# A change to a kernel

A Trainium2 kernel in Tile. Each change is traced through the code before it is run; then its result is given, and at the end why.

## The inputs

From the reference program:

~~~python
D_MODEL = 1024
BATCH = 1
SEQ = 1024
DEPTH = 2
N_MIXERS = 2
HG_HEADS = 8
HG_DK = D_MODEL // HG_HEADS
HG_DV = D_MODEL // HG_HEADS
HG_KDIM = HG_HEADS * HG_DK
HG_VDIM = HG_HEADS * HG_DV
HG_CHUNK = 64
N_HGRN = (DEPTH + 1) // 2
LRU_WIDTH = D_MODEL
LRU_BLOCKS = 4
LRU_BW = LRU_WIDTH // LRU_BLOCKS
CONV_WIDTH = 4
LRU_C = 8.0
N_LRU = DEPTH // 2
D_FF = ((8 * D_MODEL // 3 + 255) // 256) * 256
EPS = 1e-6
kernel_name = "hgrn2_rglru_interleaved_trunk"
_drawn_inputs = setup_inputs
def setup_inputs(seed: int = 0) -> dict:
    key = jax.random.key(seed)
    ks = jax.random.split(key, 24)
    f32 = jnp.float32
    D = D_MODEL
    def nrm(k, shape, fan_in):
        return jax.random.normal(k, shape, f32) * (fan_in ** -0.5)
    x = jax.random.normal(ks[0], (BATCH, SEQ, D), f32)
    norm_mix = 1.0 + 0.02 * jax.random.normal(ks[1], (DEPTH, D), f32)
    norm_ffn = 1.0 + 0.02 * jax.random.normal(ks[2], (DEPTH, D), f32)
    norm_final = 1.0 + 0.02 * jax.random.normal(ks[3], (D,), f32)
    hgrn_w_in = nrm(ks[4], (N_HGRN, D, 2 * HG_KDIM + 2 * HG_VDIM), D)
    hgrn_lb = 0.1 * jax.random.normal(ks[5], (N_HGRN + 1, HG_KDIM), f32)
    hgrn_norm = 1.0 + 0.02 * jax.random.normal(ks[6], (N_HGRN, HG_DV), f32)
    hgrn_w_out = nrm(ks[7], (N_HGRN, HG_VDIM, D), HG_VDIM)
    lru_w_in = nrm(ks[8], (N_LRU, D, 2 * LRU_WIDTH), D)
    lru_conv_w = nrm(ks[9], (N_LRU, CONV_WIDTH, LRU_WIDTH), CONV_WIDTH)
    lru_conv_b = 0.01 * jax.random.normal(ks[10], (N_LRU, LRU_WIDTH), f32)
    lru_wa = nrm(ks[11], (N_LRU, LRU_BLOCKS, LRU_BW, LRU_BW), LRU_BW)
    lru_ba = 0.01 * jax.random.normal(ks[12], (N_LRU, LRU_WIDTH), f32)
    lru_wx = nrm(ks[13], (N_LRU, LRU_BLOCKS, LRU_BW, LRU_BW), LRU_BW)
    lru_bx = 0.01 * jax.random.normal(ks[14], (N_LRU, LRU_WIDTH), f32)
    a0 = jax.random.uniform(ks[15], (N_LRU, LRU_WIDTH), f32, 0.9, 0.999)
    s = a0 ** (1.0 / LRU_C)
    lru_lambda = jnp.log(s) - jnp.log1p(-s)
    lru_w_out = nrm(ks[16], (N_LRU, LRU_WIDTH, D), LRU_WIDTH)
    ffn_w_in = nrm(ks[17], (DEPTH, D, 2 * D_FF), D)
    ffn_w_out = nrm(ks[18], (DEPTH, D_FF, D), D_FF)
    return {"x": x, "norm_mix": norm_mix, "norm_ffn": norm_ffn, "norm_final": norm_final,
            "hgrn_w_in": hgrn_w_in, "hgrn_lb": hgrn_lb, "hgrn_norm": hgrn_norm, "hgrn_w_out": hgrn_w_out,
            "lru_w_in": lru_w_in, "lru_conv_w": lru_conv_w, "lru_conv_b": lru_conv_b,
            "lru_wa": lru_wa, "lru_ba": lru_ba, "lru_wx": lru_wx, "lru_bx": lru_bx,
            "lru_lambda": lru_lambda, "lru_w_out": lru_w_out,
            "ffn_w_in": ffn_w_in, "ffn_w_out": ffn_w_out}
def setup_inputs(seed=0):
    import zlib
    import numpy as np
    out = dict(_drawn_inputs(seed))
    spreads = {}
    factors = {'norm_ffn': 2.933,
     'norm_final': 27.164,
     'hgrn_lb': 6.736,
     'hgrn_norm': 4.136,
     'lru_ba': 200.0,
     'lru_bx': 64.0,
     'lru_conv_b': 8.0,
     'lru_wa': 3.044}
    for name, (base, spread) in spreads.items():
        noise = np.random.default_rng([zlib.crc32(name.encode()), seed]).standard_normal(out[name].shape)
        drawn = base * np.exp(spread * noise) if base else spread * noise
        out[name] = __import__('jax').numpy.asarray(drawn.astype(out[name].dtype))
    for name, factor in factors.items():
        out[name] = (out[name] * factor).astype(out[name].dtype)
    return out
~~~

## The kernel

This version passes the check below.

~~~python
import math
from contextlib import ExitStack
import concourse.bass as bass
import concourse.tile as tile
from concourse import mybir
from concourse.masks import make_identity
from concourse._compat import with_exitstack
F32 = mybir.dt.float32
F32R = mybir.dt.float32r
I32 = mybir.dt.int32
U8 = mybir.dt.uint8
AF = mybir.ActivationFunctionType
ALU = mybir.AluOpType
P = 128
H = 512
EPS = 1e-6
GELU_C = 0.7978845608028654
N_ST, N_BC, N_OUT = 7000.0, 3000.0, 1500.0
G_LV, G_PK, G_PU, G_PO, LAG = 1300.0, 1000.0, 1500.0, 5500.0, 1000.0
@with_exitstack
def tile_trunk(
    ctx: ExitStack,
    tc: tile.TileContext,
    x: bass.AP,
    norm_mix: bass.AP,
    norm_ffn: bass.AP,
    norm_final: bass.AP,
    hgrn_w_in: bass.AP,
    hgrn_lb: bass.AP,
    hgrn_norm: bass.AP,
    hgrn_w_out: bass.AP,
    lru_w_in: bass.AP,
    lru_conv_w: bass.AP,
    lru_conv_b: bass.AP,
    lru_wa: bass.AP,
    lru_ba: bass.AP,
    lru_wx: bass.AP,
    lru_bx: bass.AP,
    lru_lambda: bass.AP,
    lru_w_out: bass.AP,
    ffn_w_in: bass.AP,
    ffn_w_out: bass.AP,
    out: bass.AP,
    stop: int = 99,
):
    nc = tc.nc
    _, S, D = x.shape
    KT = D // P
    NHALF = S // H
    CPH = H // P
    DFF = ffn_w_out.shape[1]
    NH = hgrn_w_in.shape[2] // (4 * P)
    NB = lru_wa.shape[1]
    cp = ctx.enter_context(tc.tile_pool(name="const", bufs=1))
    sp = ctx.enter_context(tc.tile_pool(name="work", bufs=2))
    ps = ctx.enter_context(tc.tile_pool(name="psum", bufs=8, space=bass.MemoryType.PSUM))
    dp = ctx.enter_context(tc.tile_pool(name="spill", bufs=1, space=bass.MemoryType.DRAM))
    keep = tc.keep_in_program_order
    fix = [True]
    def ordered(f):
        def g(*args, **kwargs):
            ins = f(*args, **kwargs)
            return keep(ins) if fix[0] else ins
        return g
    tt = ordered(nc.vector.tensor_tensor)
    ts = ordered(nc.vector.tensor_scalar)
    stt = ordered(nc.vector.scalar_tensor_tensor)
    vcopy = ordered(nc.vector.tensor_copy)
    act = ordered(nc.scalar.activation)
    dma = ordered(nc.sync.dma_start)
    mm = nc.tensor.matmul
    BUFS = {"slab": 57, "raw": 6, "whi": 6, "wlo": 6, "F": 1}
    def t2k(tag, name, dtype=F32):
        return sp.tile([P, H], dtype, tag=tag, name=name, bufs=BUFS.get(tag, 2))
    def slab(name, dtype=F32):
        return t2k("slab", name, dtype)
    def psb(name):
        return ps.tile([P, H], F32, tag="p", name=name, bufs=8)
    def pe(ins):
        return keep(ins)
    ident = cp.tile([P, P], F32, name="ident")
    make_identity(nc, ident[:])
    ones = cp.tile([P, P], F32, name="ones")
    nc.vector.memset(ones[:], 1.0)
    identi = cp.tile([P, P], U8, name="identi")
    nc.vector.tensor_copy(identi[:], ident[:])
    masks = {}
    for m in (1, 2, 4, 8, 16, 32):
        mf = t2k("D", f"mf{m}")[:, :P]
        nc.gpsimd.memset(mf, 0.0)
        v = mf.rearrange("p (b h m) -> p b h m", h=2, m=m)[:, :, 1, :]
        nc.gpsimd.memset(v, 1.0)
        nb = P // (2 * m)
        nc.gpsimd.affine_select(
            out=v, in_=v, pattern=[[-2 * m, nb], [0, m]], compare_op=ALU.is_ge, fill=0.0, base=0, channel_multiplier=1
        )
        nc.gpsimd.affine_select(
            out=v, in_=v, pattern=[[2 * m, nb], [0, m]], compare_op=ALU.is_ge, fill=0.0, base=m - 1, channel_multiplier=-1
        )
        mi = cp.tile([P, P], U8, name=f"mask{m}")
        nc.gpsimd.tensor_copy(mi[:], mf)
        masks[m] = mi
    xT = [cp.tile([P, S], F32, name=f"xT{d}") for d in range(KT)]
    def half_of(d, half):
        return xT[d][:, half * H : (half + 1) * H]
    ss0 = [cp.tile([P, CPH, 2], F32, name=f"ss0_{half}") for half in range(NHALF)]
    xr = {}
    def load_x(half):
        for j in range(D // H):
            for i in range(CPH):
                t0 = half * H + i * P
                xr[half, i, j] = slab(f"xr{half}_{i}_{j}")
                dma(xr[half, i, j][:], x[0, t0 : t0 + P, j * H : (j + 1) * H])
    def turn_x(half, ds, copy):
        for d in ds:
            pt = psb(f"ptx{half}_{d}")
            dj = (d * P) % H
            for i in range(CPH):
                pe(nc.tensor.transpose(pt[:, i * P : (i + 1) * P], xr[half, i, d * P // H][:, dj : dj + P], ident[:]))
            copy(half_of(d, half), pt[:])
    def square_x(half, i, j):
        junk = t2k("A", f"junk{half}_{i}_{j}")
        act(junk[:], xr[half, i, j][:], AF.Square, accum_out=ss0[half][:, i, j : j + 1])
    def factors_x(half):
        st = sp.tile([P, CPH], F32, tag="st0", name=f"st0_{half}")
        tt(st[:], ss0[half][:, :, 0], ss0[half][:, :, 1], ALU.add)
        return rsqrt(f"n0{half}", st[:], 1.0 / D, CPH)
    def split(name, src, tag="slab", lo_engine=None):
        hi = t2k({"slab": "slab", "w": "whi"}[tag], f"hi_{name}", F32R)
        lo = t2k({"slab": "slab", "w": "wlo"}[tag], f"lo_{name}", F32R)
        act(hi[:], src, AF.Copy)
        (lo_engine.tensor_tensor if lo_engine else tt)(lo[:], src, hi[:], ALU.subtract)
        return hi, lo
    def load(name, src):
        raw = t2k("raw", f"raw_{name}")
        w = raw[:]
        if len(src.shape) == 3:
            w = w.rearrange("p (k f) -> p k f", k=src.shape[1])
        dma(w, src)
        return raw[:]
    def w_cols(name, w, c0, tag="w", lo_engine=None):
        src = w[:, c0 : c0 + P].rearrange("(k p) f -> p k f", p=P)
        raws = [load(f"{name}_{j}", src[:, 4 * j : 4 * j + 4, :]) for j in range(KT // 4)]
        res = []
        for j, raw in enumerate(raws):
            hi, lo = split(f"{name}_{j}", raw, tag, lo_engine)
            res += [(hi[:, k * P : (k + 1) * P], lo[:, k * P : (k + 1) * P]) for k in range(4)]
        return res
    def w_row(name, w, r, lo_engine=None, tag="w"):
        raws = [load(f"{name}_{j}", w[r : r + P, j * H : (j + 1) * H]) for j in range(D // H)]
        res = []
        for j, raw in enumerate(raws):
            hi, lo = split(f"{name}_{j}", raw, tag, lo_engine)
            res += [(hi[:, k * P : (k + 1) * P], lo[:, k * P : (k + 1) * P]) for k in range(4)]
        return res
    clock = [0.0]
    jobs, cores = [], []
    def step(c):
        try:
            c[1] = clock[0] + next(c[0])
        except StopIteration:
            (cores if c in cores else jobs).remove(c)
    def tick(ns):
        clock[0] += ns
        for c in jobs[:]:
            if c[1] <= clock[0]:
                step(c)
        for c in cores[:2]:
            if c[1] <= clock[0] and (c is cores[0] or cores[0][2]["tail"]):
                step(c)
    def start(gen):
        c = [gen, clock[0]]
        jobs.append(c)
        return c
    def finish(c):
        while c in jobs:
            step(c)
    def gemm(pt, ops, first=True, last=True, skip=False, ns=648):
        n = len(ops)
        for i, ((wh, wl), (xh, xl)) in enumerate(ops):
            st = (first and i == 0, last and i == n - 1)
            pe(mm(pt, wh, xh, start=st[0], stop=False, skip_group_check=skip))
            pe(mm(pt, wh, xl, start=False, stop=False, skip_group_check=skip))
            pe(mm(pt, wl, xh, start=False, stop=st[1], skip_group_check=skip))
            tick(ns)
    def rsqrt(name, src, scale, n):
        m = sp.tile([P, n], F32, tag="rs_m", name=f"rm_{name}")
        ts(m[:], src, scale, EPS, ALU.mult, ALU.add)
        yi = sp.tile([P, n], I32, tag="rs_i", name=f"ri_{name}")
        ts(yi[:], m[:].bitcast(I32), -0.5, 1597463007.0, ALU.mult, ALU.add)
        y = yi[:].bitcast(F32)
        for it in range(3):
            a = sp.tile([P, n], F32, tag="rs_a", name=f"ra_{name}_{it}")
            yn = sp.tile([P, n], F32, tag="rs_y", name=f"ry_{name}_{it}")
            tt(a[:], y, y, ALU.mult)
            stt(a[:], a[:], -0.5, m[:], ALU.mult, ALU.mult)
            stt(yn[:], a[:], 1.5, y, ALU.add, ALU.mult)
            y = yn[:]
        return y
    def norm_stats(name, half):
        acc = t2k("u", f"acc_{name}")
        act(acc[:], half_of(0, half), AF.Square)
        for d in range(1, KT):
            sq = t2k("A", f"sq_{name}_{d}")
            act(sq[:], half_of(d, half), AF.Square)
            tt(acc[:], acc[:], sq[:], ALU.add)
        yield N_ST
        st = psb(f"st_{name}")
        for i in range(CPH):
            pe(mm(st[:, i : i + 1], acc[:, i * P : (i + 1) * P], ones[:, 0:1], start=True, stop=True))
        return rsqrt(name, st[:, :CPH], 1.0 / D, CPH)
    def row_scale(name, rs):
        dg = sp.tile([P, CPH, P], F32, tag="slab", name=f"dg_{name}", bufs=BUFS["slab"])
        tt(
            dg[:],
            ident[:].unsqueeze(1).to_broadcast([P, CPH, P]),
            rs.unsqueeze(2).to_broadcast([P, CPH, P]),
            ALU.mult,
        )
        yield N_BC
        bc = psb(f"bc_{name}")
        for i in range(CPH):
            pe(mm(bc[:, i * P : (i + 1) * P], ones[:], dg[:, i, :], start=True, stop=True))
        return bc
    hn = {}
    def norm_half(name, wname, wi, half, rs=None):
        nm = f"{name}{half}"
        if rs is None:
            rs = yield from norm_stats(nm, half)
        bc = yield from row_scale(nm, rs)
        hn[half] = []
        for d in range(KT):
            h = slab(f"hf_{nm}_{d}")
            stt(h[:], half_of(d, half), pc(wname, wi * KT + d), bc[:], ALU.mult, ALU.mult)
            hi, lo = split(f"hn_{nm}_{d}", h[:], lo_engine=nc.gpsimd if d % 2 else None)
            hn[half].append((hi[:], lo[:]))
            yield 0.0
    sops = {}
    def norm_strassen(name, wname, wi, half):
        nm = f"{name}{half}"
        rs = yield from norm_stats(nm, half)
        bc = yield from row_scale(nm, rs)
        K2 = KT // 2
        def normed(d):
            h = slab(f"hs_{nm}_{d}")
            stt(h[:], half_of(d, half), pc(wname, wi * KT + d), bc[:], ALU.mult, ALU.mult)
            return h
        if half == 0:
            sops["f"] = []
            for d in range(KT):
                h = normed(d)
                sops["f"].append(h)
                key = "11" if d < K2 else "21"
                sops.setdefault(key, []).append(split(f"b_{nm}_{d}", h[:], lo_engine=nc.gpsimd if d % 2 else None))
            return
        b11, b21 = sops["f"][:K2], sops["f"][K2:]
        pool = nc.gpsimd.tensor_tensor
        def part(key, j, src, on_pool):
            sops.setdefault(key, []).append(split(f"{key}_{nm}_{j}", src[:], lo_engine=nc.gpsimd if on_pool else None))
        b12, t = [], []
        for j in range(K2):
            t.append(normed(K2 + j))
            part("22", j, t[j], False)
        for j in range(K2):
            b12.append(normed(j))
            tt(t[j][:], t[j][:], b12[j][:], ALU.subtract)
            part("t3", j, t[j], False)
        for j in range(K2):
            tt(t[j][:], t[j][:], b11[j][:], ALU.add)
            part("t2", j, t[j], False)
            pool(b11[j][:], b12[j][:], b11[j][:], ALU.subtract)
            pool(b21[j][:], t[j][:], b21[j][:], ALU.subtract)
        for j in range(K2):
            part("t1", j, b11[j], False)
        for j in range(K2):
            part("t4", j, b21[j], False)
    def hn_ops(ws, half):
        return list(zip(ws, hn[half]))
    def add_x(d, half, po):
        xs = half_of(d, half)
        tt(xs, xs, po[:], ALU.add)
    rates = []
    def lower_bounds():
        lbm, lb0, lb1, omlb = small("lbm"), small("lb0"), small("lb1"), small("omlb")
        tt(lbm[:], pcs("lb", 0, KT), pcs("lb", KT, KT), ALU.max)
        tt(lb0[:], pcs("lb", 0, KT), lbm[:], ALU.subtract)
        tt(lb1[:], pcs("lb", KT, KT), lbm[:], ALU.subtract)
        act(lb0[:], lb0[:], AF.Exp)
        act(lb1[:], lb1[:], AF.Exp)
        tt(lb0[:], lb0[:], lb1[:], ALU.add)
        nc.vector.reciprocal(lb0[:], lb0[:])
        tt(omlb[:], lb1[:], lb0[:], ALU.mult)
        return omlb
    def hgrn(norms, after):
        w_in, w_out = hgrn_w_in[0], hgrn_w_out[0]
        KD = NH * P
        omlb = lower_bounds()
        ats = [sp.tile([P, CPH, P], F32, tag="slab", name=f"at{i}", bufs=BUFS["slab"]) for i in range(2)]
        for a in ats:
            nc.gpsimd.memset(a[:], 0.0)
        n_at = [0]
        state = {}
        def core(h, half, hd, qt, ft, kt, gt, vt, sink, flags):
            nm = f"{h}_{half}"
            ct = lambda a, c: a[:, c * P : (c + 1) * P]
            at = ats[n_at[0] % 2]
            n_at[0] += 1
            lv = psb(f"lv0_{nm}")
            for c in range(CPH):
                pe(mm(ct(lv, c), ct(kt, c), ct(qt, c), start=True, stop=True))
            nc.vector.copy_predicated(
                at[:], identi[:].unsqueeze(1).to_broadcast([P, CPH, P]), lv[:].rearrange("p (c t) -> p c t", t=P)
            )
            qp = t2k("D", f"qp_{nm}")
            tt(qp[:], qt[:], ft[:], ALU.mult)
            yield G_LV
            Tt = t2k("F", f"T_{nm}")
            T, off, m = ft[:], 0, 1
            while m < P:
                lv = psb(f"lv{m}_{nm}")
                if m < 64:
                    second = lambda a: a.rearrange("p (b h m) -> p b h m", h=2, m=m)[:, :, 1, :]
                    lvc = lambda c: lv[:, c * 64 : (c + 1) * 64]
                    for c in range(CPH):
                        pe(
                            mm(
                                lvc(c).rearrange("p (b m) -> p b m", m=m),
                                ct(kt, c),
                                second(ct(qp, c)),
                                start=True,
                                stop=True,
                            )
                        )
                    sel = at[:].rearrange("p c (b h m) -> p c b h m", h=2, m=m)[:, :, :, 1, :]
                    msk = second(masks[m][:]).unsqueeze(1).to_broadcast([P, CPH, P // (2 * m), m])
                else:
                    for c in range(CPH):
                        pe(
                            mm(
                                lv[0:64, c * 64 : (c + 1) * 64],
                                kt[:, c * P : c * P + 64],
                                qp[:, c * P + 64 : (c + 1) * P],
                                start=True,
                                stop=True,
                            )
                        )
                n2 = H // (2 * m)
                Tv = T.rearrange("p (n h) -> p n h", h=2)
                qv = qp[:].rearrange("p (n h m) -> p n h m", h=2, m=m)[:, :, 1, :]
                kv = kt[:].rearrange("p (n h m) -> p n h m", h=2, m=m)[:, :, 0, :]
                tt(kv, kv, Tv[:, :, 1:2].to_broadcast([P, n2, m]), ALU.mult)
                tt(qv, qv, Tv[:, :, 0:1].to_broadcast([P, n2, m]), ALU.mult)
                Tn = Tt[:, off : off + n2]
                off += n2
                tt(Tn, Tv[:, :, 0], Tv[:, :, 1], ALU.mult)
                if m < 64:
                    nc.vector.copy_predicated(
                        sel, msk, lv[:, : CPH * 64].rearrange("p (c b m) -> p c b m", c=CPH, m=m)
                    )
                else:
                    nc.scalar.copy(at[0:64, :, 64:P], lv[0:64, : CPH * 64].rearrange("p (c t) -> p c t", t=64))
                T, m = Tn, 2 * m
                yield G_LV
            pk = psb(f"pk_{nm}")
            for c in range(CPH):
                pe(nc.tensor.transpose(ct(pk, c), ct(kt, c), ident[:]))
            kT = slab(f"kT_{nm}")
            act(kT[:], pk[:], AF.Copy)
            yield G_PK
            pu = psb(f"pu_{nm}")
            vs = lambda c: vt[c // 2][:, (c % 2) * 2 * P + hd * P : (c % 2) * 2 * P + (hd + 1) * P]
            Ss = [state.get(h)]
            St = slab(f"S_{nm}")
            for c in range(CPH):
                pe(mm(ct(pu, c), ct(kT, c), vs(c), start=True, stop=True))
            for c in range(CPH):
                if half == NHALF - 1 and c == CPH - 1:
                    continue
                S1 = ct(St, c)
                if Ss[-1] is None:
                    nc.vector.tensor_copy(S1, ct(pu, c))
                else:
                    stt(S1, Ss[-1], T[:, c : c + 1], ct(pu, c), ALU.mult, ALU.add)
                Ss.append(S1)
            state[h] = Ss[-1]
            yield G_PU
            po = psb(f"po_{nm}")
            for c in range(CPH):
                pe(mm(ct(po, c), at[:, c, :], vs(c), start=True, stop=Ss[c] is None))
                if Ss[c] is not None:
                    pe(mm(ct(po, c), ct(qp, c), Ss[c], start=False, stop=True))
            sq = t2k("A", f"osq_{nm}")
            act(sq[:], po[:], AF.Square)
            ss = sp.tile([P, CPH], F32, tag="ss", name=f"ss_{nm}")
            nc.vector.tensor_reduce(
                ss[:], sq[:].rearrange("p (c v) -> p c v", v=P), mybir.AxisListType.X, ALU.add
            )
            rs = rsqrt(f"o{nm}", ss[:], 1.0 / P, CPH)
            on = slab(f"on_{nm}")
            tt(
                on[:].rearrange("p (c v) -> p c v", v=P),
                po[:].rearrange("p (c v) -> p c v", v=P),
                rs.unsqueeze(2).to_broadcast([P, CPH, P]),
                ALU.mult,
            )
            flags["tail"] = True
            yield G_PO
            pt = psb(f"pt_{nm}")
            for c in range(CPH):
                pe(nc.tensor.transpose(ct(pt, c), ct(on, c), ident[:]))
            og = t2k("B", f"og_{nm}")
            stt(og[:], pt[:], pc("hn", 0), gt[:], ALU.mult, ALU.mult)
            sink[half] = split(f"o{nm}", og[:])
        def silu_from(o, name, pt):
            sg = t2k("A", f"sg_{name}")
            act(sg[:], pt[:], AF.Sigmoid)
            tt(o[:], sg[:], pt[:], ALU.mult)
            return o
        def drain(n=0):
            while len(cores) > n:
                step(cores[0])
        def drain_tail(n=0):
            for c in cores[: max(len(cores) - n, 0)]:
                while c in cores and not c[2]["tail"]:
                    step(c)
        def value_weights(hp):
            c0 = 2 * KD + hp * 2 * P
            wv = []
            src = w_in[:, c0 : c0 + 2 * P].rearrange("(k p) f -> p k f", p=P)
            raws = [load(f"v{hp}_{j}", src[:, 2 * j : 2 * j + 2, :]) for j in range(KT // 2)]
            for j, raw in enumerate(raws):
                hi, lo = split(f"v{hp}_{j}", raw, "w", None if hp else nc.gpsimd)
                wv += [(hi[:, k * 2 * P : (k + 1) * 2 * P], lo[:, k * 2 * P : (k + 1) * 2 * P]) for k in range(2)]
            return wv
        def values_start(wv, side):
            pvs = [psb(f"pv_0_0_{c2}") for c2 in range(CPH // 2)]
            for k in range(KT):
                side(k)
                (xh, xl), (wh, wl) = hn[0][k], wv[k]
                for c in range(CPH):
                    t = slice(c * P, (c + 1) * P)
                    o = pvs[c // 2][:, (c % 2) * 2 * P : (c % 2 + 1) * 2 * P]
                    pe(mm(o, xh[:, t], wh, start=k == 0 and c % 2 == 0, stop=False, skip_group_check=True))
                    pe(mm(o, xh[:, t], wl, start=False, stop=False, skip_group_check=True))
                    pe(mm(o, xl[:, t], wh, start=False, stop=k == KT - 1, skip_group_check=True))
            vt = []
            for c2 in range(CPH // 2):
                vt.append(slab(f"vt_0_0_{c2}"))
                act(vt[-1][:], pvs[c2][:], AF.Copy)
            return vt
        def values(hp, half, wv):
            vt = []
            for c2 in range(CPH // 2):
                pv = psb(f"pv_{hp}_{half}_{c2}")
                for cc in range(2):
                    t = slice((2 * c2 + cc) * P, (2 * c2 + cc + 1) * P)
                    ops = [((xh[:, t], xl[:, t]), w) for (xh, xl), w in zip(hn[half], wv)]
                    gemm(pv[:, cc * 2 * P : (cc + 1) * 2 * P], ops, ns=327)
                if c2 == 0 and hp:
                    drain_tail(1 - half)
                vt.append(slab(f"vt_{hp}_{half}_{c2}"))
                act(vt[-1][:], pv[:], AF.Copy)
            return vt
        def unit(h, half, hd, ws, vt, sink):
            wf, wq, wg = ws
            nm = f"{h}_{half}"
            pf = psb(f"pf_{nm}")
            gemm(pf[:], hn_ops(wf, half))
            drain_tail(1)
            kt = slab(f"k_{nm}")
            ft = t2k("E", f"f_{nm}")
            act(kt[:], pf[:], AF.Sigmoid, scale=-1.0)
            ts(kt[:], kt[:], omlb[:, h : h + 1], None, ALU.mult)
            ts(ft[:], kt[:], -1.0, 1.0, ALU.mult, ALU.add)
            pq = psb(f"pq_{nm}")
            gemm(pq[:], hn_ops(wq, half))
            qt = silu_from(t2k("B", f"q_{nm}"), f"q{nm}", pq)
            pg = psb(f"pg_{nm}")
            gemm(pg[:], hn_ops(wg, half))
            drain(1)
            gt = silu_from(slab(f"g_{nm}"), f"g{nm}", pg)
            flags = {"tail": False}
            cores.append([core(h, half, hd, qt, ft, kt, gt, vt, sink, flags), clock[0] + LAG, flags])
        def out_w(hp, j, tag="w"):
            res = []
            for h in (2 * hp, 2 * hp + 1):
                hi, lo = split(f"ho{h}_{j}", load(f"ho{h}_{j}", w_out[h * P : (h + 1) * P, j * H : (j + 1) * H]), tag)
                res.append((hi, lo))
            return res
        def out_pair(hp, j, ws, halves=range(NHALF)):
            sk = sinks[2 * hp : 2 * hp + 2]
            for i in range(H // P):
                d, q = j * H // P + i, slice(i * P, (i + 1) * P)
                for hf in halves:
                    while cores and any(hf not in t for t in sk):
                        step(cores[0])
                    po = psb(f"ho_{hp}_{d}_{hf}")
                    gemm(po[:], [((w[0][:, q], w[1][:, q]), (t[hf][0][:], t[hf][1][:])) for w, t in zip(ws, sk)])
                    add_x(d, hf, po)
        sinks = []
        for h in range(NH):
            if h == 2:
                rates.extend(decay_rates())
            hp, hd = h // 2, h % 2
            sink = {}
            sinks.append(sink)
            if hd == 0:
                wv = value_weights(hp)
                if h == 0:
                    vts = [values_start(wv, norms[0])]
                    n1 = norms[1]()
                else:
                    vts = [values(hp, half, wv) for half in range(NHALF)]
            ws = [
                w_cols(f"{n}{h}", w_in, c0 + h * P, "slab" if h == 0 and c0 != KD else "w")
                for n, c0 in (("f", KD), ("q", 0), ("g", 3 * KD))
            ]
            fix[0] = False
            unit(h, 0, hd, ws, vts[0], sink)
            if h == 0:
                finish(n1)
                vts.append(values(hp, 1, wv))
            unit(h, 1, hd, ws, vts[1], sink)
            if hd == 0 and 0 < h < NH - 2:
                for j in range(D // H):
                    out_pair(hp - 1, j, out_w(hp - 1, j))
        last = [
            (hp, j, out_w(hp, j, tag)) for hp, tag in ((NH // 2 - 2, "w"), (NH // 2 - 1, "slab")) for j in range(D // H)
        ]
        for args in last:
            out_pair(*args, [0])
        n0 = start(after(0))
        for args in last:
            out_pair(*args, [1])
        drain()
        return [n0, start(after(1))]
    def decay_rates():
        sw, sden, ssq, sser = small("sw"), small("sden"), small("ssq"), small("sser")
        nhz, ncz = small("nhz"), small("ncz")
        lam = pcs("lam", 0, KT)
        keep(act(sw[:], lam, AF.Abs))
        act(sw[:], sw[:], AF.Exp, scale=-1.0)
        keep(ts(sden[:], sw[:], 2.0, None, ALU.add))
        nc.vector.reciprocal(sden[:], sden[:])
        tt(sw[:], sw[:], sden[:], ALU.mult)
        tt(ssq[:], sw[:], sw[:], ALU.mult)
        ts(sser[:], ssq[:], 1.0 / 17, 1.0 / 15, ALU.mult, ALU.add)
        for n in (13, 11, 9, 7, 5, 3, 1):
            tt(sser[:], sser[:], ssq[:], ALU.mult)
            ts(sser[:], sser[:], 1.0 / n, None, ALU.add)
        tt(sser[:], sser[:], sw[:], ALU.mult)
        ts(sw[:], lam, -1.0, 0.0, ALU.mult, ALU.max)
        stt(sw[:], sser[:], 2.0, sw[:], ALU.mult, ALU.add)
        ts(nhz[:], sw[:], 4.0, None, ALU.mult)
        ts(ncz[:], sw[:], -8.0, None, ALU.mult)
        return nhz, ncz
    def lru(norms, after):
        w_in, w_out = lru_w_in[0], lru_w_out[0]
        TB = lru_wa.shape[2] // P
        W = NB * TB * P
        tails, carry = {}, {}
        nhz, ncz = rates
        def conv_half(n, half, ws):
            res = []
            for i in range(TB):
                c = n * TB + i
                nm = f"{c}_{half}"
                pu = psb(f"pu_{nm}")
                gemm(pu[:], hn_ops(ws[i], half))
                uc = slab(f"uc_{nm}")
                act(uc[:], pu[:], AF.Identity, bias=pc("cb", c), scale=pc("cw", 3 * KT + c))
                for s in (1, 2, 3):
                    w = pc("cw", (3 - s) * KT + c)
                    stt(uc[:, s:H], pu[:, 0 : H - s], w, uc[:, s:H], ALU.mult, ALU.add)
                    if half:
                        stt(uc[:, 0:s], tails[c][:, 3 - s : 3], w, uc[:, 0:s], ALU.mult, ALU.add)
                if half + 1 < NHALF:
                    tails[c] = sp.tile([P, 3], F32, tag="tail", name=f"tail_{nm}")
                    nc.vector.tensor_copy(tails[c][:], pu[:, H - 3 : H])
                res.append((uc, split(f"uc{nm}", uc[:])))
            return res
        def conv_w(n):
            return [w_cols(f"u{n * TB + i}", w_in, W + (n * TB + i) * P, "w", nc.gpsimd) for i in range(TB)]
        def gelu_w(c):
            return w_cols(f"y{c}", w_in, c * P, "w", nc.gpsimd)
        def gelu2(c, half, wy):
            nm = f"{c}_{half}"
            py = psb(f"py_{nm}")
            gemm(py[:], hn_ops(wy, half))
            y2 = slab(f"y2_{nm}")
            act(y2[:], py[:], AF.Square, scale=math.sqrt(0.044715))
            stt(y2[:], y2[:], 1.0, py[:], ALU.add, ALU.mult)
            act(y2[:], y2[:], AF.Tanh, scale=GELU_C)
            stt(y2[:], y2[:], 1.0, py[:], ALU.add, ALU.mult)
            return y2
        def recur(n, ucs, y2s, res, hold):
            wab = []
            for gname, w in (("a", lru_wa[0]), ("x", lru_wx[0])):
                raw = load(f"{gname}{n}", w[n].rearrange("(k p) f -> p k f", p=P))
                wab.append(split(f"{gname}{n}", raw, "w", nc.gpsimd))
            for half in range(NHALF):
                gates, ths = [], []
                for i in range(TB):
                    c = n * TB + i
                    nm = f"{c}_{half}"
                    for gi, bname in enumerate(("ba", "bx")):
                        pg = psb(f"pg{gi}_{nm}")
                        wh, wl = wab[gi]
                        cols = [slice((k * TB + i) * P, (k * TB + i + 1) * P) for k in range(TB)]
                        us = [ucs[half][k][1] for k in range(TB)]
                        gemm(
                            pg[:],
                            [((wh[:, q], wl[:, q]), (u[0][:], u[1][:])) for q, u in zip(cols, us)],
                        )
                        g = t2k("E" if gi else "B", f"gt{gi}_{nm}")
                        keep(act(g[:], pg[:], AF.Sigmoid, bias=pc(bname, c)))
                        gates.append(g)
                for i in range(TB):
                    c = n * TB + i
                    ths.append(t2k("D", f"th_{c}_{half}"))
                    keep(act(ths[i][:], gates[2 * i][:], AF.Tanh, scale=nhz[:, c : c + 1]))
                for i in range(TB):
                    c = n * TB + i
                    r, th = gates[2 * i], ths[i]
                    keep(act(r[:], r[:], AF.Exp, scale=ncz[:, c : c + 1]))
                    stt(th[:], r[:], 1.0, th[:], ALU.add, ALU.mult)
                    ts(r[:], th[:], -1.0, 1.0, ALU.mult, ALU.add)
                    stt(th[:], r[:], 1.0, th[:], ALU.add, ALU.mult)
                for i in range(TB):
                    c = n * TB + i
                    nm = f"{c}_{half}"
                    r, ig, th = gates[2 * i], gates[2 * i + 1], ths[i]
                    uc = ucs[half][i][0]
                    keep(act(th[:], th[:], AF.Sqrt))
                    nc.gpsimd.tensor_tensor(ig[:], ig[:], uc[:], ALU.mult)
                    tt(th[:], th[:], ig[:], ALU.mult)
                    hs = t2k("A", f"hs_{nm}")
                    nc.vector.tensor_tensor_scan(
                        hs[:], r[:], th[:], carry[c][:] if half else 0.0, ALU.mult, ALU.add
                    )
                    if half + 1 < NHALF:
                        carry[c] = sp.tile([P, 1], F32, tag="carry", name=f"carry_{nm}")
                        nc.vector.tensor_copy(carry[c][:], hs[:, H - 1 : H])
                    hold[i, half] = hs
                    if (i, half) in y2s:
                        mixed(n, i, half, y2s, res, hold)
                yield half
        def mixed(n, i, half, y2s, res, hold):
            y2 = y2s[i, half]
            stt(y2[:], hold[i, half][:], 0.5, y2[:], ALU.mult, ALU.mult)
            res[i, half] = split(f"my{n * TB + i}_{half}", y2[:])
        def project(n, my, ws, halves=range(NHALF)):
            for d in range(KT):
                for hf in halves:
                    po = psb(f"po_l{n}_{d}_{hf}")
                    ms = [my[i, hf] for i in range(len(ws))]
                    gemm(po[:], [(w[d], (m[0][:], m[1][:])) for w, m in zip(ws, ms)])
                    add_x(d, hf, po)
        def project_w(n, tag="w"):
            return [w_row(f"lo{n}_{i}", w_out, (n * TB + i) * P, nc.gpsimd, tag) for i in range(TB)]
        finish(norms[0])
        prev = None
        for n in range(NB):
            wu = conv_w(n)
            ucs = [conv_half(n, 0, wu)]
            y2s = {}
            c0 = n * TB
            if n == 0:
                wy = gelu_w(c0)
                y2s[0, 0] = gelu2(c0, 0, wy)
                finish(norms[1])
                ucs.append(conv_half(n, 1, wu))
                y2s[0, 1] = gelu2(c0, 1, wy)
            else:
                ucs.append(conv_half(n, 1, wu))
                wy = gelu_w(c0)
                for half in range(NHALF):
                    y2s[0, half] = gelu2(c0, half, wy)
                if n < NB - 1:
                    ws = project_w(n - 1)
                    project(n - 1, prev, ws, [0])
                    project(n - 1, prev, ws, [1])
            if n == NB - 1:
                wl = project_w(n, "slab")
            my, hold = {}, {}
            wys = {}
            for half in recur(n, ucs, y2s, my, hold):
                for i in range(1, TB):
                    wys[i] = wys.get(i) or gelu_w(c0 + i)
                    y2s[i, half] = gelu2(c0 + i, half, wys[i])
                    mixed(n, i, half, y2s, my, hold)
            if n < NB - 1:
                prev = my
        ws = project_w(NB - 2)
        project(NB - 2, prev, ws, [0])
        project(NB - 1, my, wl, [0])
        n0 = start(after(0))
        project(NB - 2, prev, ws, [1])
        project(NB - 1, my, wl, [1])
        return [n0, start(after(1))]
    def ffn(l, norms, after):
        w_in, w_out = ffn_w_in[l], ffn_w_out[l]
        NF = DFF // P
        K2 = KT // 2
        hd = [dp.tile([P, S], F32, name=f"hd{l}_{f}") for f in range(NF)]
        add = nc.gpsimd.tensor_tensor
        def products(pts, name, srcs, op, first=True):
            ws = [split(f"{name}_{i}", src, "w") for i, src in enumerate(srcs)]
            for k in range(K2):
                q = slice(k * P, (k + 1) * P)
                for pt, (hi, lo) in zip(pts, ws):
                    xh, xl = sops[op][k]
                    gemm(pt[:], [((hi[:, q], lo[:, q]), (xh[:], xl[:]))], first and k == 0, True, True)
        def product(pt, name, src, op, first=True):
            products([pt], name, [src], op, first)
        def quarter(f, up, j):
            src = w_in[j * D // 2 : (j + 1) * D // 2, up * DFF + f * P : up * DFF + (f + 1) * P]
            return load(f"fi{l}_{f}_{up}_{j}", src.rearrange("(k p) f -> p k f", p=P))
        def begin(f):
            nm = f"{l}_{f}"
            a11, a12 = quarter(f, 0, 0), quarter(f, 0, 1)
            pa, pb = psb(f"pa_{nm}"), psb(f"pb_{nm}")
            product(pa, f"a11_{nm}", a11, "11")
            product(pb, f"a12_{nm}", a12, "21")
            c11 = t2k("A", f"c11_{nm}")
            act(c11[:], pa[:], AF.Copy)
            tt(c11[:], c11[:], pb[:], ALU.add)
            act(c11[:], c11[:], AF.Silu)
            return a11, a12, pa, c11
        def sums(f, a11, a12):
            a21, a22 = quarter(f, 1, 0), quarter(f, 1, 1)
            s1, s2 = t2k("D", f"s1_{l}_{f}")[:], t2k("E", f"s2_{l}_{f}")[:]
            add(s1, a21, a22, ALU.add)
            add(s2, s1, a11, ALU.subtract)
            add(a12, a12, s2, ALU.subtract)
            add(a11, a11, a21, ALU.subtract)
            return s1, s2, a11, a12, a22
        def store(f, half, t):
            nc.sync.dma_start(hd[f][:, half * H : (half + 1) * H], t[:])
        def rest(f, a11, a12, pa, c11):
            nm = f"{l}_{f}"
            s1, s2, s3, s4, a22 = sums(f, a11, a12)
            pc_, pd = psb(f"pc_{nm}"), psb(f"pd_{nm}")
            product(pa, f"s2_{nm}", s2, "t2", False)
            u2 = t2k("B", f"u2_{nm}")
            act(u2[:], pa[:], AF.Copy)
            product(pc_, f"s1_{nm}", s1, "t1")
            product(pa, f"s3_{nm}", s3, "t3", False)
            u3 = t2k("u", f"u3_{nm}")
            act(u3[:], pa[:], AF.Copy)
            c22 = t2k("u", f"c22_{nm}")
            tt(c22[:], u3[:], pc_[:], ALU.add)
            product(pd, f"a22_{nm}", a22, "t4")
            tt(u3[:], u3[:], pd[:], ALU.subtract)
            tt(c11[:], c11[:], u3[:], ALU.mult)
            store(f, 0, c11)
            product(pc_, f"s4_{nm}", s4, "22", False)
            tt(u2[:], u2[:], pc_[:], ALU.add)
            act(u2[:], u2[:], AF.Silu)
            tt(u2[:], u2[:], c22[:], ALU.mult)
            store(f, 1, u2)
        def rest_pair(begun):
            F2 = range(len(begun))
            ss = [sums(f, *begun[f][:2]) for f in F2]
            banks = lambda n: [psb(f"{n}_{l}_{f}") for f in F2]
            col = lambda i: [t[i] for t in ss]
            p3, p7 = banks("p3"), banks("p7")
            products(p3, f"s4_{l}", col(3), "22")
            products(p7, f"s3_{l}", col(2), "t3")
            pas = [b[2] for b in begun]
            products(pas, f"s2_{l}", col(1), "t2", False)
            u2, u3 = [], []
            for f in F2:
                u2.append(t2k("B", f"u2_{l}_{f}"))
                u3.append(t2k("u", f"u3_{l}_{f}"))
                act(u2[f][:], pas[f][:], AF.Copy)
                tt(u3[f][:], u2[f][:], p7[f][:], ALU.add)
                tt(u2[f][:], u2[f][:], p3[f][:], ALU.add)
            p5, p4 = banks("p5"), banks("p4")
            products(p5, f"s1_{l}", col(0), "t1")
            for f in F2:
                tt(u2[f][:], u2[f][:], p5[f][:], ALU.add)
                act(u2[f][:], u2[f][:], AF.Silu)
                c22 = t2k("F", f"c22_{l}_{f}")
                tt(c22[:], u3[f][:], p5[f][:], ALU.add)
                tt(c22[:], c22[:], u2[f][:], ALU.mult)
                store(f, 1, c22)
            products(p4, f"a22_{l}", col(4), "t4")
            for f in F2:
                c11 = begun[f][3]
                tt(u3[f][:], u3[f][:], p4[f][:], ALU.subtract)
                tt(c11[:], c11[:], u3[f][:], ALU.mult)
                store(f, 0, c11)
        NJ, DG = NF // 2, KT // 2
        sub, plus = ALU.subtract, ALU.add
        ht = {}
        def h_tile(f, half):
            ht[f, half] = slab(f"ht{l}_{f}_{half}")
            keep(nc.sync.dma_start(ht[f, half][:], hd[f][:, half * H : (half + 1) * H]))
            return ht[f, half][:]
        def w_part(name, f, cols, tag="raw"):
            raw = t2k(tag, f"raw_{name}")
            keep(nc.sync.dma_start(raw[:], w_out[f * P : (f + 1) * P, cols * H : (cols + 1) * H]))
            return raw[:]
        def pair(name, wsrc, xsrc, w_lo=None):
            w = split(f"w{name}", wsrc, "w", w_lo)
            return w, split(f"x{name}", xsrc)
        def mul(pt, ops, first=False, tiles=range(DG)):
            (wh, wl), (xh, xl) = ops
            for i in tiles:
                q = slice(i * P, (i + 1) * P)
                gemm(pt[i][:], [((wh[:, q], wl[:, q]), (xh[:], xl[:]))], first, True, True)
        def loads(r, j):
            nm = f"{l}_{r}_{j}"
            top, bot = 2 * j, 2 * j + 1
            if r == 0:
                return w_part(f"a11{nm}", top, 0, "slab"), h_tile(top, 1), w_part(f"a12{nm}", bot, 0, "slab"), h_tile(bot, 1)
            if r == 3:
                return (w_part(f"a22{nm}", bot, 1),)
            res = w_part(f"a11{nm}", top, 0), w_part(f"a21{nm}", top, 1), w_part(f"a22{nm}", bot, 1)
            if r == 1:
                return res + (h_tile(top, 0), h_tile(bot, 0))
            return res + (w_part(f"a12{nm}", bot, 0, "slab"),)
        def items(r, j, ld):
            nm = f"{l}_{r}_{j}"
            top, bot = 2 * j, 2 * j + 1
            if r == 0:
                return pair(f"1{nm}", ld[0], ld[1], nc.gpsimd), pair(f"2{nm}", ld[2], ld[3], nc.gpsimd)
            if r == 3:
                return pair(f"4{nm}", ld[0], ht[bot, 1][:], nc.gpsimd), None
            a11, a21, a22 = ld[:3]
            s1, s2 = t2k("D", f"ds1{nm}"), t2k("E", f"ds2{nm}")
            if r == 1:
                b11, b21, b12, b22 = ht[top, 1][:], ht[bot, 1][:], ld[3], ld[4]
                keep(add(s1[:], a21, a22, plus))
                keep(add(s2[:], s1[:], a11, sub))
                t2 = t2k("A", f"dt2{nm}")
                tt(b11, b12, b11, sub)
                tt(t2[:], b22, b11, sub)
                tt(b21, b21, t2[:], sub)
                return pair(f"6{nm}", s2[:], t2[:]), pair(f"5{nm}", s1[:], b11)
            a12 = ld[3]
            b12, b22 = ht[top, 0][:], ht[bot, 0][:]
            keep(add(s1[:], a11, a21, sub))
            keep(add(s2[:], a22, s1[:], sub))
            keep(add(s2[:], a12, s2[:], sub))
            tt(b12, b22, b12, sub)
            return pair(f"7{nm}", s1[:], b12), pair(f"3{nm}", s2[:], b22)
        def close_a(r):
            for i in range(DG):
                d, half = [(i, 1), (i, 0), (DG + i, 0), (DG + i, 1)][r]
                add_x(d, half, pa[i])
        def close_b(r):
            for i in range(DG):
                d, half = [(i, 1), (DG + i, 0), (i, 0)][r]
                add_x(d, half, pb[i])
        seq = [(r, j) for r in range(4) for j in range(NJ)]
        lds, its = {}, {}
        def ahead(n, n_ld):
            for m in range(n_ld + 1):
                if n + m < len(seq) and n + m not in lds:
                    lds[n + m] = loads(*seq[n + m])
            if n < len(seq) and n not in its:
                its[n] = items(*seq[n], lds[n])
        finish(norms[0])
        begun = [begin(0), begin(1)]
        finish(norms[1])
        rest_pair(begun)
        for f in range(2, NF - 1):
            rest(f, *begin(f))
        b0 = begin(NF - 1)
        for n in range(2):
            lds[n] = loads(*seq[n])
        rest(NF - 1, *b0)
        sops.clear()
        pa, pb = [[psb(f"p{n}_{l}_{i}") for i in range(DG)] for n in "ab"]
        res = []
        late = None
        ahead(0, 1)
        for n, (r, j) in enumerate(seq):
            ahead(n + 1, 1)
            for m in (2, 3) if r == 3 else ():
                ahead(n + m, 1)
            ia, ib = its[n]
            mul(pa, ia, n == 0)
            if late:
                rb, jb, ops = late
                mul(pb, ops, rb < 2 and jb == 0)
                if jb == NJ - 1:
                    close_b(rb)
                    if rb == 2:
                        res.append(start(after(0)))
            late = ib and (r, j, ib)
            if j == NJ - 1:
                close_a(r)
        return res + [start(after(1))]
    def final_half(half):
        stats = norm_stats(f"fin{half}", half)
        d0 = next(stats)
        for d in range(KT):
            ts(half_of(d, half), half_of(d, half), pc("fin", d), None, ALU.mult)
        yield d0
        try:
            next(stats)
        except StopIteration as e:
            rs = e.value
        for i in range(CPH):
            t0 = half * H + i * P
            for g in range(KT // 4):
                pt = psb(f"ptf{half}_{i}_{g}")
                for j in range(4):
                    pe(nc.tensor.transpose(pt[:, j * P : (j + 1) * P], xT[4 * g + j][:, t0 : t0 + P], ident[:]))
                ot = t2k("raw", f"ot{half}_{i}_{g}")
                if g % 2:
                    ts(ot[:], pt[:], rs[:, i : i + 1], None, ALU.mult)
                else:
                    act(ot[:], pt[:], AF.Copy, scale=rs[:, i : i + 1])
                nc.sync.dma_start(out[0, t0 : t0 + P, g * H : (g + 1) * H], ot[:])
            yield N_OUT
    def dump():
        for d in range(KT):
            nc.sync.dma_start(out[0, d * P : (d + 1) * P, :], xT[d][:])
    def nothing():
        return
        yield
    phases = [
        (hgrn, lambda hf: norm_strassen("n1", "ffn", 0, hf)),
        (lambda n, ah: ffn(0, n, ah), lambda hf: norm_half("n2", "mix", 1, hf)),
        (lru, lambda hf: norm_strassen("n3", "ffn", 1, hf)),
        (lambda n, ah: ffn(1, n, ah), final_half),
    ]
    load_x(0)
    vecs = [
        ("mix", norm_mix.rearrange("l (k p) -> (l k) p", p=P)),
        ("ffn", norm_ffn.rearrange("l (k p) -> (l k) p", p=P)),
        ("fin", norm_final.rearrange("(k p) -> k p", p=P)),
        ("lb", hgrn_lb.rearrange("l (k p) -> (l k) p", p=P)),
        ("hn", hgrn_norm.rearrange("l (k p) -> (l k) p", p=P)),
        ("cw", lru_conv_w.rearrange("j l (k p) -> (j l k) p", p=P)),
        ("cb", lru_conv_b.rearrange("l (k p) -> (l k) p", p=P)),
        ("ba", lru_ba.rearrange("l (k p) -> (l k) p", p=P)),
        ("bx", lru_bx.rearrange("l (k p) -> (l k) p", p=P)),
        ("lam", lru_lambda.rearrange("l (k p) -> (l k) p", p=P)),
    ]
    rows = t2k("F", "rows")[:, :P]
    nrows = sum(v.shape[0] for _, v in vecs)
    col = {}
    r0 = 0
    for name, v in vecs:
        dma(rows[r0 : r0 + v.shape[0], :], v)
        col[name] = r0
        r0 += v.shape[0]
    for j in range(D // H):
        for i in range(CPH):
            square_x(0, i, j)
    turn_x(0, range(KT // 2), vcopy)
    turn_x(0, range(KT // 2, KT), lambda o, i: act(o, i, AF.Copy))
    rs0 = factors_x(0)
    prm_ps = psb("prm_ps")
    pe(nc.tensor.transpose(prm_ps[:, :nrows], rows[:nrows, :], ident[:nrows, :nrows]))
    prm = cp.tile([P, P], F32, name="prm")
    vcopy(prm[:, :nrows], prm_ps[:, :nrows])
    def pc(name, i):
        return prm[:, col[name] + i : col[name] + i + 1]
    def pcs(name, i, n):
        return prm[:, col[name] + i : col[name] + i + n]
    def small(name, n=KT):
        return cp.tile([P, n], F32, name=name)
    norm0 = norm_half("n0", "mix", 0, 0, rs0)
    next(norm0)
    def first_half(k):
        if k == 0:
            load_x(1)
        next(norm0, None)
        square_x(1, k % CPH, k // CPH)
    def second_half():
        def job():
            for d in range(KT):
                turn_x(1, [d], vcopy if d % 2 else lambda o, i: act(o, i, AF.Copy))
                yield 0.0
            yield from norm_half("n0", "mix", 0, 1, factors_x(1))
        return start(job())
    norms = [first_half, second_half]
    for i, (ph, ah) in enumerate(phases):
        if i == stop:
            dump()
            return
        norms = ph(norms, ah if i + 1 != stop else (lambda hf: nothing()))
    for n in norms:
        finish(n)
_INS = [
    "x", "norm_mix", "norm_ffn", "norm_final", "hgrn_w_in", "hgrn_lb", "hgrn_norm", "hgrn_w_out",
    "lru_w_in", "lru_conv_w", "lru_conv_b", "lru_wa", "lru_ba", "lru_wx", "lru_bx", "lru_lambda",
    "lru_w_out", "ffn_w_in", "ffn_w_out",
]
_OUTS = [((1, 1024, 1024), "float32")]
def kernel(**inputs):
    import numpy as _np
    import concourse.bacc as _bacc
    import concourse.tile as _tile
    from concourse import mybir as _mybir
    from concourse.bass_utils import run_bass_kernel_spmd as _run
    nc = _bacc.Bacc("TRN2", target_bir_lowering=False, num_devices=1)
    arrays, args = {}, []
    for name in _INS:
        a = _np.ascontiguousarray(inputs[name])
        arrays[f"in_{name}_dram"] = a
        args.append(nc.dram_tensor(f"in_{name}_dram", a.shape, _mybir.dt.from_np(a.dtype), kind="ExternalInput").ap())
    for i, (shape, dtype) in enumerate(_OUTS):
        dt = _mybir.dt.from_np(_np.dtype(dtype))
        args.append(nc.dram_tensor(f"out_{i}_dram", shape, dt, kind="ExternalOutput").ap())
    with _tile.TileContext(nc) as tc:
        tile_trunk(tc, *args)
    r = _run(nc, [arrays], core_ids=[0])
    return r.results[0]["out_0_dram"]
~~~

## The check

Each version is built for the chip and then run in the instruction-level simulator with its race detector on. The run must end, and the outputs must be finite and agree with the reference within bounds. A version can fail by a data race, a semaphore race, a deadlock, NaN or inf, wrong values, a read of memory that it has not written, or a refusal by the build. The simulator fills memory that was never written with NaN and refuses most reads of bytes that still belong to an earlier tile. Tile gives a tile its slot at its first write; tiles of one tag take their slots in the order in which the code first writes them, while other ready work may be reordered; a deadlock over slots is found when the kernel is built.

## Change 1, to the kernel above

~~~diff
--- before.py
+++ after.py
@@ -581,8 +581,8 @@
             return res
         def conv_w(n):
             return [w_cols(f"u{n * TB + i}", w_in, W + (n * TB + i) * P, "w", nc.gpsimd) for i in range(TB)]
-        def gelu_w(c):
-            return w_cols(f"y{c}", w_in, c * P, "w", nc.gpsimd)
+        def gelu_w(c, tag="w"):
+            return w_cols(f"y{c}", w_in, c * P, tag, nc.gpsimd)
         def gelu2(c, half, wy):
             nm = f"{c}_{half}"
             py = psb(f"py_{nm}")
@@ -663,11 +663,14 @@
         for n in range(NB):
             wu = conv_w(n)
             ucs = [conv_half(n, 0, wu)]
-            y2s = {}
+            y2s, wys = {}, {}
             c0 = n * TB
             if n == 0:
                 wy = gelu_w(c0)
                 y2s[0, 0] = gelu2(c0, 0, wy)
+                wys = {i: gelu_w(c0 + i, "slab") for i in range(1, TB)}
+                for i in wys:
+                    y2s[i, 0] = gelu2(c0 + i, 0, wys[i])
                 finish(norms[1])
                 ucs.append(conv_half(n, 1, wu))
                 y2s[0, 1] = gelu2(c0, 1, wy)
@@ -683,9 +686,10 @@
             if n == NB - 1:
                 wl = project_w(n, "slab")
             my, hold = {}, {}
-            wys = {}
             for half in recur(n, ucs, y2s, my, hold):
                 for i in range(1, TB):
+                    if (i, half) in y2s:
+                        continue
                     wys[i] = wys.get(i) or gelu_w(c0 + i)
                     y2s[i, half] = gelu2(c0 + i, half, wys[i])
                     mixed(n, i, half, y2s, my, hold)
~~~

### Trace

1. Hunks in order.
 - `gelu_w(c, tag="w")` passes its tag to `w_cols`, so its hi/lo pieces can go to tag `slab` instead of `whi`/`wlo`.
 - For `n == 0`, the weights of column tile 1 are loaded to `slab`, and `gelu2(1, 0, ...)` moves before `finish(norms[1])`. This adds one `p` bank use, one `y2` slab and four weight slabs there.
 - `wys` is now created at the top of each n. The consuming loop skips pairs already in `y2s`.

2. Sizes: LRU_BW=256, so TB=2, NB=4, KT=8, and `range(1, TB)` is just i=1. `w_cols` makes KT//4=2 raws, each split into hi and lo. `split` maps "slab" to `slab` for hi and lo: four [128,512] F32R tiles of 2 KiB. Shapes and dtypes equal those of `whi`/`wlo`. The Pool subtract reads the SBUF raw and hi only, and no PSUM. The `w_cols(..., "slab")` form already serves head 0.

3. Is (1,0) mixed exactly once? At n=0, half 0, `recur` reaches i=1, sets `hold[i, half] = hs`, then finds `(1, 0)` in `y2s` and calls `mixed`, filling `my[1,0]`. After the yield, `(1,0) in y2s` gives `continue`. At half 1, i=1 is absent when `recur` tests it, so no mixing occurs there. The loop then takes `wys.get(1)`, a non-empty list, runs `gelu2(1, 1, wys[1])` and mixes. All four `my` entries exist once.

4. Does a middle or last n inherit stale weights? At n=1 and n=3, `y2s, wys = {}, {}` is run first. `y2s` then holds only (0,0) and (0,1), so i=1 loads `gelu_w(3)` or `gelu_w(7)` with tag w at half 0 and reuses it at half 1, as before. Nothing stale reaches them.

5. Are the operands of the moved matmuls ready? `gelu2(1, 0)` reads `hn[0]`, filled by `finish(norms[0])`. Ticks in its eight gemms may step the half-1 norm job; that job assigns `hn[1]` and only reads xT half 1. `hn[0]` is untouched. `conv_half(0, 1)` still follows `finish(norms[1])`.

6. Weight tags at n=0: `wu` holds 4 of 6 `whi`, `wy` holds 2. All six stay live through half 1 of conv and gelu. A third w-tag weight here would wait on readers later in the kept PE order; the new tiles use `slab`, so they take none. In `recur`, `wab` takes two `whi` after `wu` is finished. The six `raw` slots free at each split, with no later dependence.

7. Does `slab` (57) run out? Before `recur` at n=0: `hn` 32, `ucs` 2·2·3=12, `y2` for (0,0),(0,1),(1,0) 3, weights 4: 51. The norm temporaries `hf` and `dg` release inside the norm job, when half-1 `uc` is not yet allocated: 16+16+6+2+4=44 plus a few. In `recur` half 0, `my[0,0]` gives 53, then 52 after `y2(0,0)` goes; `my[1,0]` gives 54, then 53. Half 0's six `uc` tiles end, leaving 47. Half 1 adds `my[0,1]` (49, then 48), `y2(1,1)` (49) and `my[1,1]` (51). The peak of 54 fits.

8. Does the later pressure grow? At n=1 start, `hn` 32 and `my` 8 remain; the four weight slabs die with the `gelu2(1,1)` matmuls, which precede n=1's PE work. At n=3 a raw sum gives 32+8+12+2+8=62, over 57. However, the gate matmuls and `uc` reads of half 0 need no new slab, so six tiles release while the `wl` writes wait. Half-1 gates can likewise release four more. That part is unchanged by the diff.

9. PSUM: the new `py_1_0` is the next tile of the eight-slot tag. Its readers are the Square and the two `stt` operations, each with a single PSUM input. They write `y2` without any later PE result, so the bank frees. Its group starts with start=True and ends with stop=True in its own bank.

10. Tag A: `hs` (0,0) and (1,0) occupy two slots. Mixing both inside `recur` needs `my` slabs, available by step 7, so both release before half 1's scans. The yield no longer stands between hold and use. `carry` copies are unchanged.

11. Numerically, `gelu2` and `mixed` keep their inputs and formulas; only placement moves. The riskiest access is the first write of the four weight slabs, held until `gelu2(1, 1)`. The 54-of-57 count closes it, together with `y2s, wys = {}, {}`. No fault was found, so a pass is expected, with slab ordering as the residual risk.

Verdict before the run: it passes the check (chance of passing: 89 in 100).

### Result

The version passed the check.

## Why change 1 passed

A near version deadlocked:

~~~text
DeadlockException: Deadlock detected!
Tile hi_y1_0_11760 (needed by I-11762, InstActivation from kernel.py::62) is waiting for a slot of tag 'whi' of pool 'work' (bufs=6); all of that tag's slots are held by hi_u0_0_11520, hi_u0_1_11524, hi_u1_0_11532, hi_u1_1_11536, hi_y0_0_11665, hi_y0_1_11669.
Tile raw_u3_0_12096 (needed by I-12097, InstDMACopy from kernel.py::62) is waiting for a slot of tag 'raw' of pool 'work' (bufs=6); all of that tag's slots are held by raw_a0_11902, raw_u2_0_12084, raw_u2_1_12086, raw_x0_11908, raw_y1_0_11756, raw_y1_1_11758.
If the tiles on a line above must be live at the same time, raise bufs= for their tag or give some of them another tag.
[cut]
~~~

From that version to this one:

~~~diff
--- before.py
+++ after.py
@@ -582,6 +582,6 @@
         def conv_w(n):
             return [w_cols(f"u{n * TB + i}", w_in, W + (n * TB + i) * P, "w", nc.gpsimd) for i in range(TB)]
-        def gelu_w(c):
-            return w_cols(f"y{c}", w_in, c * P, "w", nc.gpsimd)
+        def gelu_w(c, tag="w"):
+            return w_cols(f"y{c}", w_in, c * P, tag, nc.gpsimd)
         def gelu2(c, half, wy):
             nm = f"{c}_{half}"
@@ -669,5 +669,5 @@
                 wy = gelu_w(c0)
                 y2s[0, 0] = gelu2(c0, 0, wy)
-                wys = {i: gelu_w(c0 + i) for i in range(1, TB)}
+                wys = {i: gelu_w(c0 + i, "slab") for i in range(1, TB)}
                 for i in wys:
                     y2s[i, 0] = gelu2(c0 + i, 0, wys[i])
~~~

The risk is holding a fourth set of column weights, after `u0`, `u1` and `y0`, across the half-1 work. At n = 0, `conv_half(n, 1, wu)` and `gelu2(c0, 1, wy)` run after the new `gelu2(c0 + i, 0, wys[i])`, and `pe` keeps the matmuls in program order. `wu` needs four `whi` tiles and `wy` two, so all six are live when `gelu_w(1)` splits.

In the near version these weights used tag `w`. Its message says `hi_y1_0` waits for `whi` while `hi_u0_0`, `hi_u0_1`, `hi_u1_0`, `hi_u1_1`, `hi_y0_0` and `hi_y0_1` hold it. Their last readers come after matmuls that need `hi_y1_0`: a cycle. The blocked split also keeps `raw_y1_0` and `raw_y1_1`; the `raw_u3_0` line is likely a consequence.

Here `gelu_w(c0 + i, "slab")` puts hi and lo into `slab`. Before `recur`, a count gives 32 + 12 + 3 + 4 = 51 of 57 slots, with an upper bound of 54 in half 0. The rule, that a tile waits while its tag's slots are all held, comes from the message; live times come from the code.

Values hold too: `(1, 0)` is mixed inside `recur` and skipped by `continue`.

On a chip. No chip run of this version is shown, and a pass in the simulator leaves that open.

The trace in hindsight. The forecast was right. Steps 6 and 7 decided it: step 6 named the `whi` cycle that the near run shows, and step 7 counted the slabs. Recounted, 51, 53, 52, 54, 53, 47 and then 49, 48, 49, 51 all stand as upper bounds, since some tiles die earlier.

Step 5 is false in "its eight gemms": `gelu2` calls `gemm` once, with eight ops and so eight ticks; its conclusion is unaffected.

Step 8's 62 for n = 3 stands. Its doubt, whether slots are released in time, is settled for this build by the pass.

To carry over. When a weight load is moved ahead of work that still needs earlier weights, list which tiles of its tag are live until later in-order matmuls; if that already fills the tag, check that the new tag has room until the last reader.
